# A change to a kernel

A Trainium2 kernel in raw Bass. Each change is traced through the code before it is run; then its result is given, and at the end why.

## The inputs

From the reference program:

~~~python
D_MODEL = 1024
BATCH = 1
SEQ = 128
DEPTH = 2
DEC_BATCH = 1
DEC_SEQ = 256
PAST_LEN = 128
GRID_W = 64
HEAD_DIM = 64
NA_HEADS = 6
NA_WIN_ROWS = 8
NA_WIN_COLS = 16
RET_HEADS = 6
RET_CHUNK = 128
DIFF_HEADS = 4
DIFF_D = 32
DIFF_DV = 64
NA_W = NA_HEADS * HEAD_DIM
RET_W = RET_HEADS * HEAD_DIM
DIFF_W = DIFF_HEADS * DIFF_DV
MIX_W = NA_W + RET_W + DIFF_W
IN_SPLITS = (NA_W, NA_W, NA_W, RET_W, RET_W, RET_W, RET_W, DIFF_W, DIFF_W, DIFF_W)
IN_COLS = sum(IN_SPLITS)
N_GROUPS = 4
EXPERTS_PER_GROUP = 8
N_EXPERTS = N_GROUPS * EXPERTS_PER_GROUP
TOP_K_IN_GROUP = 2
EXPERT_FF = 256
Q_BLOCK = 128
ROPE_BASE = 10000.0
LN_EPS = 1e-5
NEG_INF = -1e30
ALPHA = (2.0 * DEPTH) ** 0.25
BETA = (8.0 * DEPTH) ** -0.25
kernel_name = 'hybrid_na_retention_diffattn_hmoe_flow_step'
~~~

The reference program's inputs, by name, type and shape:

~~~text
x_prompt: float32 [1, 128, 1024]
x_sample: float32 [1, 256, 1024]
c: float32 [1, 1024]
cache_na_k: float32 [1, 2, 128, 6, 64]
cache_na_v: float32 [1, 2, 128, 6, 64]
state_ret: float32 [1, 2, 2, 6, 64, 64]
cache_diff_k: float32 [1, 2, 128, 4, 64]
cache_diff_v: float32 [1, 2, 128, 4, 64]
c_ctx: float32 [1024]
w_mod: float32 [2, 1024, 6144]
b_mod: float32 [2, 6144]
w_in: float32 [2, 1024, 3456]
na_rel_bias: float32 [2, 6, 15, 31]
ret_decay: float32 [2, 2, 6]
ret_gn_w: float32 [2, 384]
ret_gn_b: float32 [2, 384]
diff_lambda: float32 [2, 4, 32]
diff_norm_w: float32 [2, 256]
w_out: float32 [2, 1024, 1024]
ln1_w: float32 [2, 1024]
ln1_b: float32 [2, 1024]
router_group: float32 [2, 1024, 4]
router_expert: float32 [2, 1024, 32]
exp_w_gate: float32 [2, 32, 1024, 256]
exp_w_up: float32 [2, 32, 1024, 256]
exp_w_down: float32 [2, 32, 256, 1024]
ln2_w: float32 [2, 1024]
ln2_b: float32 [2, 1024]
~~~

## The kernel

This version passes the check below. Parts that the changes do not touch are left out, as marked.

~~~python
import math
from collections import deque
from contextlib import ExitStack
import numpy as np
import concourse.bass as bass
from concourse import mybir
F32 = mybir.dt.float32
I32 = mybir.dt.int32
U32 = mybir.dt.uint32
ALU = mybir.AluOpType
ACT = mybir.ActivationFunctionType
AX = mybir.AxisListType
P = 128
D = 1024
DEPTH = 2
CTX = 128
LAT = 256
TOKENS = CTX + LAT
TILES = TOKENS // P
CH = D // P
GRID_W = 64
HD = 64
NA_HEADS = 6
WIN_ROWS = 8
WIN_COLS = 16
RET_HEADS = 6
DIFF_HEADS = 4
DIFF_D = 32
NA_W = NA_HEADS * HD
RET_W = RET_HEADS * HD
DIFF_W = DIFF_HEADS * HD
# ... lines 32 to 34 left out
EXPERTS = GROUPS * PER_GROUP
# ... lines 36 to 40 left out
NA_SCALE = HD ** -0.5
RET_SCALE = HD ** -0.5
DIFF_SCALE = DIFF_D ** -0.5
# ... lines 44 to 46 left out
GPAIRS = PER_GROUP // 2
# ... lines 48 to 53 left out
UCOL = UNIT // CH
MOD_W = UNIT
# ... lines 56 to 59 left out
WIN = WIN_D + WIN_N + WIN_R
assert sum(w for _, w in WIN) == IN_COLS
# ... lines 62 to 66 left out
WORK = 0
HT = 0
NQT = 3072
NKT = NQT + 3 * TOKENS
RQT = NKT + 3 * 512
RKT = RQT + 3 * TOKENS
DQT = RKT + 3 * TOKENS
DKT = DQT + 2 * TOKENS
MODROW_E = 0
# ... lines 76 to 83 stand in the diff
ARENA = NKC + NA_W
C_NV, C_RK, C_RV, C_RG, C_DQ, C_DK, C_DV = 0, 384, 768, 1152, 1536, 1792, 2048
C_NAO, C_RETO, C_DIFFO = C_DK, C_RK, C_DQ
# ... lines 87 to 94 left out
K_ID, K_TRI, K_ONE, K_A, K_B = 0, 128, 256, 384, 512
# ... lines 96 to 126 left out
        for a, at in enumerate((pos // GRID_W, pos % GRID_W)):
# ... lines 128 to 150 left out
    k[:, K_16:K_16 + ROUNDS_MAX - 2] = PAIRS * np.arange(1, ROUNDS_MAX - 1)
    return k
def layer_constants():
# ... lines 154 to 162 stand in the diff
def front_order():
    jobs, drains, banks, order = [], [], [], []
    plain = []
    def job(kind, what, where, to=None):
        jobs.append((kind, what, where))
        plain.append(0)
        drains.append(to or ("act", "dve")[len(plain) % 2])
        banks.append(6 + (len(plain) - 1) % 2)
        order.append(("job", len(jobs) - 1))
    def mod(b, ch):
        jobs.append(("mod", b, ch))
        drains.append("act" if ch == CH - 1 else None)
# ... lines 175 to 185 left out
    job("ck", 0, None, "act")
    job("pT", 0, 3, "act")
    job("cdk", 0, None, "act")
    order.append(("lambda", 0))
    for n, (kind, b) in enumerate((("dqT", 0), ("dqT", 1), ("dkT", 0), ("dkT", 1))):
        job(kind, b, None, ("act", "dve")[n % 2])
    beside = [("pT", cb, 3 + cb // 2) for cb in range(1, 6)]
# ... lines 193 to 200 stand in the diff
        order.append(("att", u))
# ... lines 202 to 212 stand in the diff
        for x in late[:n]:
            mod(*x)
        late = late[n:]
        if step:
            order.append(step)
    return jobs, drains, banks, order
JOBS, DRAIN, BANK, FRONT = front_order()
DRAINED = {e: [sum(d == e for d in DRAIN[:n + 1]) for n in range(len(JOBS))] for e in ("act", "dve")}
JOB_NO = {k: n for n, k in enumerate(JOBS)}
# ... lines 222 to 224 left out
    kind, what, where = JOBS[j]
# ... lines 226 to 253 left out
        for unit in loads_of(l):
# ... lines 255 to 267 left out
IDX_BANK = (6, 7, 7, 7, 7)
def keys_of(tile):
    return P if tile == 0 else LAT + P
# ... lines 271 to 275 left out
        self.sem, self.step, self.start = sem, step, start
    def at(self, i, k):
        return i * self.step + (k + self.start)
# ... lines 279 to 281 left out
    def link(self, ins, wait=lambda eng, signal, value: eng.wait_ge(signal.sem, value)):
        self.n += 1
        ins.then_inc(self.links.sem, 1)
        wait(self.eng, self.links, self.links.at(self.i, self.n))
def build(nc, x_prompt, x_sample, c, cache_na_k, cache_na_v, state_ret, cache_diff_k, cache_diff_v, c_ctx,
# ... lines 287 to 292 left out
    modd = nc.dram_tensor("mod_rows", (DEPTH, MOD_BLOCKS - 1, 2, MOD_W), F32).ap()
    toeplitz = nc.dram_tensor("toeplitz", (DEPTH, 2, GRID_W, NA_HEADS * 6 * GRID_W), F32).ap()
    with ExitStack() as ctx:
        def sb(name, shape, dt=F32):
            return ctx.enter_context(nc.sbuf_tensor(name, shape, dt))
        def signal(name, step=0, start=0):
            s = Signal(ctx.enter_context(nc.semaphore(name)), step, start)
            if start:
                started.append(s)
            return s
# ... lines 303 to 311 left out
        na_vc = sb("na_vc", [P, NA_W])
        df_kc = sb("df_kc", [P, DIFF_W])
        df_vc = sb("df_vc", [P, DIFF_W])
        s0 = sb("s0", [P, 2, 3, HD])
        bias = sb("bias", [P, NA_HEADS, 6, GRID_W])
# ... lines 317 to 330 left out
        stats = sb("stats", [P, N_ATT, 6])
# ... lines 332 to 337 left out
        ps = ctx.enter_context(nc.psum_tensor("ps", [P, 8, 512], F32))
        ident = kc[:, K_ID:K_ID + P]
        ones = kc[:, K_ONE:K_ONE + P]
        def at(base, *dims):
            n = math.prod(dims)
            v = arena[:, base:base + n]
            if len(dims) == 2:
                return v.rearrange("p (a b) -> p a b", a=dims[0])
            if len(dims) == 3:
                return v.rearrange("p (a b c) -> p a b c", a=dims[0], b=dims[1])
            return v
        hT = at(HT, CH, TOKENS)
        nqT, nkT = at(NQT, 3, TOKENS), at(NKT, 3, 512)
        rqT, rkT = at(RQT, 3, TOKENS), at(RKT, 3, TOKENS)
        dqT, dkT = at(DQT, 2, TOKENS), at(DKT, 2, 512)
# ... lines 353 to 365 stand in the diff
        z = at(Z, D)
        gate2 = [bias[:, :, :, :].rearrange("p h r c -> p (h r c)")[:, k * D:(k + 1) * D] for k in range(2)]
        def row_tile(l, name, k):
            return gate2[k] if name == "gate2" else ring[:, SPOT[l, ("rows", name)][0], k * D:(k + 1) * D]
        h2, h2T = at(H2, TILES, D), at(H2T, CH, TOKENS)
# ... lines 371 to 428 left out
        job_ready = signal("job_ready", len(JOBS))
# ... lines 430 to 441 left out
        sct_ready, sc_ready = signal("sct_ready", 3), signal("sc_ready", 3)
        ret_ready, ret_done = signal("ret_ready", 3), signal("ret_done", 3)
# ... lines 444 to 450 stand in the diff
        mixT_act = signal("mixT_act", 2 * TILES)
        y_ready = signal("y_ready", TILES)
# ... lines 453 to 505 left out
        def wait_released(eng, l, unit):
# ... lines 507 to 509 left out
            elif kind in ("win", "mod"):
                eng.wait_ge(job_ready.sem, job_ready.at(l, LAST_JOB[unit] + 1))
# ... lines 512 to 526 left out
                eng.wait_ge(o_down.sem, o_down.at(items_before(eng, l + 1), 0))
        def wait_drained(eng, l, *whose):
            for e, done in (("act", job_act), ("dve", job_dve)):
# ... lines 530 to 535 stand in the diff
        def _(sp):
            for s in started:
                sp.sem_inc(s.sem, 1)
# ... lines 539 to 543 left out
            def load_rows(l, name):
                before = SPOT[l, ("rows", name)][2]
                wait_released(sp, *before)
                for k in range(2):
                    if name == "ln1":
                        src = (ln1_w, ln1_b)[k][l:l + 1]
                    else:
                        b = 1 if name in ROWS_LATE[1] else 2
                        c0 = D * ROWS_LATE[b].index(name)
                        src = modd[l, b - 1, k:k + 1, c0:c0 + D]
                    sp.dma_start(row_tile(l, name, k), src.to_broadcast([P, D])).then_inc(rows_in.sem, 16)
            def store_rows(l, b):
                wait_drained(sp, l, JOB_NO["mod", b, CH - 1])
# ... lines 557 to 560 left out
            def load_gate2(l):
                sp.wait_ge(negmax_ready.sem, negmax_ready.at(l, N_ATT))
                for k in range(2):
                    sp.dma_start(gate2[k], modd[l, 1, k:k + 1, D:2 * D].to_broadcast([P, D])).then_inc(gate2_in.sem, 16)
            def small_loads(l):
                n = [0]
                def load(dst, src):
                    n[0] += 1
                    sp.dma_start(dst, src).then_inc(small_in.sem, 16)
# ... lines 570 to 588 left out
            def bias_loads(l):
# ... lines 590 to 592 left out
                for half in range(2):
                    sp.dma_start(bias[64 * half:64 * half + 64, :, :, :].rearrange("p h r c -> p (h r c)"),
                                 toeplitz[one, half].rearrange("o p n -> (o p) n")).then_inc(bias_in.sem, 16)
            def load(l, unit):
# ... lines 597 to 600 left out
                if kind == "early" or kind == "mod":
                    layer, b, ch = (what[0], 0, what[1]) if kind == "early" else (l, *what)
                    dst = places_of_unit[place]
                    src = w_mod[layer, :, b * MOD_W:(b + 1) * MOD_W].rearrange("(p c) n -> p c n", p=P)[:, ch, :]
                elif kind == "win":
                    c, w = WIN[what[0]]
                    dst = places_of_unit[place].rearrange("p (c n) -> p c n", c=CH)[:, :, 0:w]
                    src = w_in[l, :, c:c + w].rearrange("(p c) n -> p c n", p=P)
                elif kind == "wout":
                    c = what[0] * UCOL
                    dst = places_of_unit[place].rearrange("p (c n) -> p c n", c=CH)
                    src = w_out[l, :, c:c + UCOL].rearrange("(c p) n -> p c n", p=P)
                else:
                    pair, part, which = what
                    dst, src = places_of_unit[place], expert_unit(l, 2 * pair + which, part)
                sp.dma_start(dst, src).then_inc(ring_full[place].sem, 16)
            def expert_unit(l, e, kind):
                w = (exp_w_gate, exp_w_up, exp_w_down)[kind]
                src = w.rearrange("l e (p c) n -> (l e) p (c n)", p=P)[bass.ds(l * EXPERTS + e, 1)]
# ... lines 620 to 672 left out
        def _(pe):
# ... lines 674 to 676 left out
            def unit(l, name):
                return place_of(l, name).rearrange("p (c n) -> p c n", c=CH)
# ... lines 679 to 707 left out
            def front_job(l, j):
# ... lines 709 to 730 left out
                elif kind == "pN":
                    if what == 0:
                        wait_drained(pe, l, JOB_NO["xT", where, 0], JOB_NO["xT", where, 1])
# ... lines 734 to 737 left out
                else:
# ... lines 739 to 743 left out
                    elif kind == "nkc":
                        wait_drained(pe, l, *[JOB_NO["pT", cb, 3 + cb // 2] for cb in (3, 4, 5)])
                        parts = [nkT[:, i, 0:P] for i in range(3)]
                    elif kind == "rkT":
                        wait_drained(pe, l, *[JOB_NO["pN", u, t] for u in (8, 9) for t in range(TILES)])
                        parts = [pn[:, i, C_RK + what * P:C_RK + (what + 1) * P] for i in range(TILES)]
                    else:
                        pe.wait_ge(rope_done.sem, rope_done.at(l, 2))
                        wait_drained(pe, l, JOB_NO["pN", 0, 0], JOB_NO["pN", 1, 0])
                        c0 = {"dqT": C_DQ, "dkT": C_DK}[kind] + what * P
# ... lines 754 to 756 left out
                mm.then_inc(job_ready.sem, 1)
            def half(h):
                return slice(64 * (h % 2), 64 * (h % 2) + 64)
            def ret_states(l):
                pe.wait_ge(kx_ready.sem, kx_ready.at(l, 1))
                pe.wait_ge(exp_done.sem, exp_done.at(l, N_ATT))
# ... lines 763 to 768 left out
            def ret_scores(l, t):
                b = 2 if t != 1 else 0
                if t == 0:
                    wait_drained(pe, l, *[JOB_NO["rkT", i, None] for i in range(3)], JOB_NO["pT", 11, 14], JOB_NO["pT", 10, 13])
# ... lines 773 to 781 left out
            def ret_out(l, t):
# ... lines 783 to 785 left out
                else:
                    pe.wait_ge(head_done.sem, head_done.at(l, N_ATT))
                for h in range(RET_HEADS):
                    cols = slice(h * HD, (h + 1) * HD)
# ... lines 790 to 799 left out
            def scores(l, u):
                kind, t, h = ATT[u]
                if u >= 2:
                    pe.wait_ge(exp_done.sem, exp_done.at(l, u - 1))
                if u == 0:
                    wait_drained(pe, l, *[JOB_NO[k, b, None] for k in ("dqT", "dkT") for b in range(2)], JOB_NO["cdk", 0, None])
                elif u == N_DIFF:
                    wait_drained(pe, l, JOB_NO["pT", 5, 5], JOB_NO["pT", 4, 5], JOB_NO["ck", 0, None])
# ... lines 808 to 815 stand in the diff
                        mm = pe.matmul(ps[:, 2 * (u % 2) + i, 0:n],
                                       dqT[at32:at32 + 32, h // 2, t * P:(t + 1) * P],
                                       dkT[at32:at32 + 32, h // 2, keys], start=True, stop=True)
# ... lines 819 to 833 stand in the diff
                pe.wait_ge(probsT_copied.sem, probsT_copied.at(l, u + 1))
                if u == 0:
# ... lines 836 to 854 stand in the diff
                    pe.wait_ge(diff_normed.sem, diff_normed.at(l, 1))
                    pe.wait_ge(job_act.sem, job_act.at(l, job_act.step))
# ... lines 857 to 865 stand in the diff
                if t == 0:
                    pe.wait_ge(ret_done.sem, ret_done.at(l, TILES))
                for u in range(OUT_UNITS):
                    name = ("wout", u)
                    if t == 0:
# ... lines 871 to 877 stand in the diff
                mm.then_inc(y_ready.sem, 1)
            def rows_logits(l, t):
# ... lines 880 to 1028 left out
            for l in range(DEPTH):
                pe.wait_ge(row_act.sem, row_act.at(l, 0))
                pe.wait_ge(row_dve.sem, row_dve.at(l, 0))
                for kind, i in FRONT:
                    if l == 0 and kind == "job" and i == JOB_NO["pN", 0, 0]:
                        early_mods(0, 0, CH)
                        early_columns(0)
                    if kind == "job":
                        front_job(l, i)
# ... lines 1038 to 1046 stand in the diff
                    elif kind == "scores":
                        ret_scores(l, i)
                    elif kind == "out":
# ... lines 1050 to 1077 left out
        def drain_to(kind, what, where):
            if kind == "pT":
                dst = nqT[:, what, :] if what < 3 else nkT[:, what - 3, 0:TOKENS] if what < 6 else rqT[:, what - 9, :]
                return TOKENS, dst
            if kind == "pN":
                c0, w = col_of_win(what), WIN[what][1]
# ... lines 1084 to 1091 left out
        def bank_4(b):
            return ps[:, b, :].rearrange("p (a t) -> p a t", a=4)
        def job_view(j, n, dst):
            src = ps[:, BANK[j], 0:n]
            return src.rearrange("p (a b) -> p a b", b=P) if len(dst.shape) == 3 else src
        @block.scalar
        def _(act):
# ... lines 1099 to 1102 left out
            def tables(l, part):
                if part == 0:
                    act.wait_ge(lg_a.sem, lg_a.at(l, 1))
                    act.activation(lg[:, 1], lg[:, 0], ACT.Exp, scale=-1.0).then_inc(lg_b.sem, 1)
                    act.wait_ge(lg_b.sem, lg_b.at(l, 1))
                    act.activation(lg[:, 2], lg[:, 1], ACT.Ln, bias=ones[:, 0:1]).then_inc(lg_b.sem, 1)
# ... lines 1109 to 1119 left out
                elif part == 2:
                    act.wait_ge(dec_exponent.sem, dec_exponent.at(l, 1))
                    act.activation(decay[:, :, :], decay[:, :, :], ACT.Exp).then_inc(tables_ready.sem, 1)
            def drain_job(l, j):
# ... lines 1124 to 1126 left out
                act.wait_ge(job_ready.sem, job_ready.at(l, j + 1))
                bank = ps[:, BANK[j], :]
                if kind == "mod":
                    act.activation(modrow_l[what - 1], bank, ACT.Copy).then_inc(job_act.sem, 1)
                elif kind == "xT":
                    if what == 0 and where == 0:
                        act.wait_ge(early_done.sem, early_done.at(l, 2))
                    k, cols = min(what, 1), slice(what * P, (what + 1) * P)
                    for i in range(4):
                        ch = 4 * where + i
                        ins = act.activation(hT[:, ch, cols], bank[:, i * P:(i + 1) * P], ACT.Identity,
                                             bias=modc[:, 0, ch, k:k + 1], scale=modc[:, 1, ch, k:k + 1])
                    ins.then_inc(job_act.sem, 1)
                else:
                    n, dst = drain_to(kind, what, where)
                    act.activation(dst, job_view(j, n, dst), ACT.Copy, scale=RET_SCALE if kind == "rkT" else 1.0)\
                        .then_inc(job_act.sem, 1)
            def early_rows(l):
                act.wait_ge(early_ready.sem, early_ready.at(l, CH))
                act.activation(modrow_e, ps[:, 1, :], ACT.Copy).then_inc(early_done.sem, 1)
            def early_columns(l):
                act.wait_ge(early_ready.sem, early_ready.at(l, CH + 1))
                cols = ps[:, 1, 0:4 * CH].rearrange("p (c s k) -> p s c k", s=2, k=2)
                act.activation(modc[:, 0], cols[:, 0], ACT.Copy)
                act.activation(modc[:, 1], cols[:, 1], ACT.Identity, bias=ones[:, 0:1]).then_inc(early_done.sem, 1)
            def exponentials(l, u):
                kind, t, h = ATT[u]
                n = keys_of(t)
                eb = (eb_n if kind == "na" else eb_d)[u % 2]
# ... lines 1156 to 1167 stand in the diff
                                             bias=stats[:, u, i:i + 1], scale=DIFF_SCALE,
                                             accum_out=stats[:, u, 2 + i:3 + i])
                    ins.then_inc(exp_done.sem, 1)
            def copy_probs_T(l, u):
                kind, t, h = ATT[u]
                n = keys_of(t)
# ... lines 1174 to 1182 stand in the diff
                    act.activation(pn[:, t, C_RG:C_RG + RET_W], pn[:, t, C_RG:C_RG + RET_W], ACT.Silu)\
                        .then_inc(swish_ready.sem, 1)
            def copy_rows_T(l, i):
                act.wait_ge(xt_ready.sem, xt_ready.at(l, 2 * i + 1))
                act.activation(xgT[i % 2][:, 0:4, :].rearrange("p a b -> p (a b)"), ps[:, 7, :], ACT.Copy)\
# ... lines 1188 to 1195 left out
            def rows_half(l, i):
# ... lines 1197 to 1199 left out
                act.activation(yb[i % 2][:, 0:512], ps[:, 5, :], ACT.Copy).then_inc(row_act.sem, 1)
            def item(l, i):
# ... lines 1202 to 1212 left out
                act.activation(yb[0][:, 0:512], ps[:, 5, :], ACT.Copy).then_inc(o_act.sem, 1)
            for l in range(DEPTH):
                if l == 0:
                    early_rows(0)
                    early_columns(0)
# ... lines 1218 to 1224 stand in the diff
                            copy_probs_T(l, i - 1)
                        if i < N_ATT:
                            exponentials(l, i)
                    elif kind == "lambda":
                        act.wait_ge(lam_dot.sem, lam_dot.at(l, 1))
                        act.activation(lam[:, 2:4], lam[:, 0:2], ACT.Exp).then_inc(lam_exp.sem, 1)
                    elif kind == "tables":
                        tables(l, i)
                    elif kind == "swish":
                        swish(l)
                one = bass.ds(l, 1)
# ... lines 1236 to 1242 stand in the diff
                    act.wait_ge(h2_ready.sem, h2_ready.at(l, t + 1))
                    if t == 0:
                        act.dma_start(h2d[0:1], h2[0:1, 0, :]).then_inc(h2_stored.sem, 16)
                    act.dma_start(h2d[1 + t * P:1 + (t + 1) * P], h2[:, t, :]).then_inc(h2_stored.sem, 16)
                    for b in range(1 if t == TILES - 1 else 2):
                        act.wait_ge(h2T_ready.sem, h2T_ready.at(l, 2 * t + b + 1))
                        act.activation(h2T[:, 4 * b:4 * b + 4, t * P:(t + 1) * P], bank_4(6 + b), ACT.Copy)\
# ... lines 1250 to 1255 left out
                act.activation(gtmp, gtmp, ACT.Exp).then_inc(gexp_done.sem, 1)
                act.wait_ge(gexp_in.sem, gexp_in.at(l, 2))
                act.activation(gst[:, 4, :], gst[:, 4, :], ACT.Exp).then_inc(gexp_done.sem, 1)
# ... lines 1259 to 1287 left out
        def _(dve):
# ... lines 1289 to 1293 left out
            def drain_job(l, j):
# ... lines 1295 to 1300 left out
                dve.wait_ge(job_ready.sem, job_ready.at(l, j + 1))
                if kind == "xT":
                    k, cols = min(what, 1), slice(what * P, (what + 1) * P)
# ... lines 1304 to 1308 left out
                else:
                    n, dst = drain_to(kind, what, where)
                    dve.tensor_copy(dst, job_view(j, n, dst)).then_inc(job_dve.sem, 1)
            def lambdas(l, chain):
                dve.wait_ge(small_in.sem, small_in.at(l, small_in.step))
                chain.link(dve.tensor_tensor(lamt[:, :, :], lamp[:, 0::2, :], lamp[:, 1::2, :], ALU.mult))
                dve.tensor_reduce(lam[:, 0:2], lamt[:, :, :], AX.X, ALU.add).then_inc(lam_dot.sem, 1)
# ... lines 1316 to 1338 left out
            def rotate(l, t, chain):
                wait_drained(dve, l, JOB_NO["pN", 0, t], JOB_NO["pN", 1, t])
# ... lines 1341 to 1346 left out
                for xx in range(2):
                    src = halves[:, :, 1 - xx, :].rearrange("p (g a) d -> p g a d", a=2)
                    dst = swh[:, :, xx, :].rearrange("p (g a) d -> p g a d", a=2)
# ... lines 1350 to 1355 left out
            def heads(v):
                return v.rearrange("p (h d) -> p h d", d=HD)
            def over(v, n):
# ... lines 1359 to 1365 stand in the diff
                                            over(kdec[:, a, :], HD), ALU.mult)
                ins.then_inc(kx_ready.sem, 1)
            def ret_states(l, chain):
                dve.wait_ge(state_ready.sem, state_ready.at(l, 1))
                dve.tensor_copy(sctx.rearrange("p a b c -> p (a b c)"), ps[:, 1, 0:6 * HD])
# ... lines 1371 to 1373 left out
                dve.tensor_tensor(snew.rearrange("p a b c -> p (a b c)"), snew.rearrange("p a b c -> p (a b c)"),
                                  ps[:, 0, 0:6 * HD], ALU.add).then_inc(state_done.sem, 1)
# ... lines 1376 to 1386 left out
            def add_up(l, t, chain):
                out = pn[:, t, C_RETO:C_RETO + RET_W]
                dve.wait_ge(ret_ready.sem, ret_ready.at(l, t + 1))
                if t == 0:
                    dve.tensor_copy(out, ps[:, 4, 0:RET_W]).then_inc(ret_done.sem, 1)
                else:
# ... lines 1393 to 1399 left out
                    dve.tensor_tensor(out, rt[:, 0, :], ps[:, 4, 0:RET_W], ALU.add).then_inc(ret_done.sem, 1)
# ... lines 1401 to 1406 left out
                chain.link(dve.tensor_reduce(sums, heads(sq_r), AX.X, ALU.add))
                dve.tensor_scalar(norm_s[:, 2, t * RET_HEADS:(t + 1) * RET_HEADS], sums, 1.0 / HD, LN_EPS,
                                  ALU.mult, ALU.add).then_inc(ret_var.sem, 1)
            def maxima(l, u, chain):
                kind, t, h = ATT[u]
# ... lines 1412 to 1433 stand in the diff
            def after_exp(l, u, chain):
# ... lines 1435 to 1459 stand in the diff
            def diff_moments(l, chain):
                for t in range(TILES):
                    o = pn[:, t, C_DIFFO:C_DIFFO + DIFF_W]
                    chain.link(dve.tensor_tensor(sq_d, o, o, ALU.mult))
                    chain.link(dve.tensor_reduce(diff_s[:, 0, t * DIFF_HEADS:(t + 1) * DIFF_HEADS],
                                                 heads(sq_d), AX.X, ALU.add))
# ... lines 1466 to 1480 left out
            def mixed_rows(l, t, chain):
# ... lines 1482 to 1496 left out
                if t == TILES - 1:
                    dve.wait_ge(h2T_ready.sem, h2T_ready.at(l, 2 * TILES))
                    dve.tensor_copy(h2T[:, 4:8, t * P:], bank_4(7)).then_inc(h2T_dve.sem, 1)
# ... lines 1500 to 1582 left out
            def indices(l, k):
                a, b = IDX_STEPS[k]
                dve.wait_ge(idx_ready.sem, idx_ready.at(l, k + 1))
                cols = slice(2 * a, 2 * b)
                for w in range(2):
                    hp, src = halves(IDX_BANK[k], a % GPAIRS, b - a, w)
# ... lines 1589 to 1591 left out
                for w in range(2):
                    hp, src = halves(IDX_BANK[k], a % GPAIRS, b - a, w)
# ... lines 1594 to 1610 left out
            def item(l, o0, i):
# ... lines 1612 to 1622 left out
                for w in range(2):
                    hp, src = halves(7, 0, 1, w)
# ... lines 1625 to 1627 left out
                for w in range(2):
                    hp, src = halves(7, 0, 1, w)
# ... lines 1630 to 1638 left out
                dve.tensor_copy(yb[0][:, 512:D], ps[:, 6, :]).then_inc(o_dve.sem, 1)
            for l in range(DEPTH):
                chain = Chain(dve, dve_link, l)
# ... lines 1642 to 1648 stand in the diff
                    elif kind == "lambda":
                        lambdas(l, chain)
                    elif kind == "att":
                        if i < N_ATT:
# ... lines 1653 to 1657 left out
                    elif kind == "dmom":
                        dve.wait_ge(head_done.sem, head_done.at(l, N_DIFF))
# ... lines 1660 to 1720 left out
        def _(pool):
# ... lines 1722 to 1752 left out
            def fetch(l, i):
# ... lines 1754 to 1756 left out
                pool.indirect_dma_start(xr[i % 2], None, h2d, bass.IndirectOffsetOnAxis(ap=idxu[:, 2 * i + 1:2 * i + 2], axis=0),
                                        bounds_check=TOKENS, oob_is_err=False).then_inc(xr_in[i % 2].sem, 16)
# ... lines 1759 to 1764 left out
            def item(l, i):
                wait_alone(pool, o_known, o_known.at(i, 1))
                wait_alone(pool, xt_ready, xt_ready.at(l, 2 * PAIRS))
                pool.indirect_dma_start(xr[0], None, h2d, bass.IndirectOffsetOnAxis(ap=oidxu[:, 1:2], axis=0),
                                        bounds_check=TOKENS, oob_is_err=False).then_inc(o_xr_in.sem, 16)
# ... lines 1770 to 1775 left out
            for l in range(DEPTH):
# ... lines 1777 to 1780 left out
                wait_drained(pool, l, JOB_NO["pN", 1, 0], JOB_NO["pN", 2, 0])
# ... lines 1782 to 1796 left out
                wait_drained(pool, l, JOB_NO["nkc", 0, None], JOB_NO["pN", 6, 0], JOB_NO["pN", 7, 0])
# ... lines 1798 to 1803 left out
                for t in range(TILES):
                    own = slice(t * RET_HEADS, (t + 1) * RET_HEADS)
# ... lines 1806 to 1814 left out
                    pool.tensor_tensor(r, r, pn[:, t, C_RG:C_RG + RET_W], ALU.mult).then_inc(ret_normed.sem, 1)
# ... lines 1816 to 1833 left out
                        item(l, i)
                for t in range(TILES):
# ... lines 1836 to 1842 stand in the diff
        'w_out', 'ln1_w', 'ln1_b', 'router_group', 'router_expert', 'exp_w_gate', 'exp_w_up', 'exp_w_down',
        'ln2_w', 'ln2_b']
_OUTS = [(1, CTX, D), (1, LAT, D), (1, DEPTH, CTX, NA_HEADS, HD), (1, DEPTH, CTX, NA_HEADS, HD),
         (1, DEPTH, 2, RET_HEADS, HD, HD), (1, DEPTH, CTX, DIFF_HEADS, 2 * DIFF_D), (1, DEPTH, CTX, DIFF_HEADS, HD)]
def kernel(**inputs):
# ... lines 1848 to 1854 left out
    for name, a in given.items():
        arrays[f"in_{name}"] = a
        args.append(nc.dram_tensor(f"in_{name}", a.shape, mybir.dt.from_np(a.dtype), kind="ExternalInput").ap())
    for i, shape in enumerate(_OUTS):
        args.append(nc.dram_tensor(f"out_{i}", shape, F32, kind="ExternalOutput").ap())
# ... lines 1860 to 1862 left out
~~~

## The check

Each version is built for the chip and then run in the instruction-level simulator with its race detector on. The run must end, and the outputs must be finite and agree with the reference within bounds. A version can fail by a data race, a semaphore race, a deadlock, NaN or inf, wrong values, a read of memory that it has not written, or a refusal by the build. The simulator fills memory that was never written with NaN and refuses most reads of bytes that still belong to an earlier tile.

## Change 1, to the kernel above

~~~diff
--- before.py
+++ after.py
@@ -76,8 +76,10 @@
 MODROW_L = (DQT, DQT + 512)
 ROPE_T = RQT
 EB_D, PT_D = RQT, RQT + 4 * TOKENS
-EB_N, PT_N = DQT, DQT + 2 * TOKENS
+EB_N = (DQT, RQT)
+PT_N = (DQT + 2 * TOKENS, RQT + 2 * TOKENS)
 SQ_D = DQT + 4 * TOKENS
+KX = NQT
 PN = DKT + 2 * 512
 PN_W = 2304
 NKC = PN + 3 * PN_W
@@ -154,9 +156,10 @@
     lam = [0.8 - 0.6 * math.exp(-0.3 * l) for l in range(DEPTH)]
     return np.array([[v, 1.0 - v] for v in lam], np.float32)
 MIX_BANK = (6, 2, 6)
+MIX_BLOCKS = ((3, 4, 5), (6, 7))
 ATT = [("diff", t, h) for t in (1, 2, 0) for h in range(DIFF_HEADS)]
 N_DIFF = len(ATT)
-ATT += [("na", t, h) for t in (1, 2, 0) for h in range(NA_HEADS)]
+ATT += [("na", t, h) for t in (1, 2, 0) for h in range(0, NA_HEADS, 2)]
 N_ATT = len(ATT)
 ROWS_LATE = {1: ("gate1", "shift2"), 2: ("scale2", "gate2")}
 ROW_FILLS = ("gate1", "shift2", "ln1", "scale2")
@@ -193,8 +196,8 @@
     beside += [("pN", u, t) for u in (6, 7) for t in range(TILES)] + [("nkc", 0, None)]
     assert len(beside) == N_DIFF
     beside += [("pN", u, t) for u in range(8, 13) for t in range(TILES)]
-    beside += [("pT", 9, 13), ("pT", 10, 13), ("pT", 11, 14)]
-    assert len(beside) == N_ATT
+    each = [1] * N_DIFF + [2] * 6 + [1] * 3
+    assert len(beside) == sum(each) and len(each) == N_ATT
     extra = {N_DIFF + 2: ("dmom", 0), N_DIFF + 3: ("tables", 0), N_DIFF + 4: ("tables", 1), N_DIFF + 5: ("tables", 2),
              N_DIFF + 6: ("tables", 3)}
     for u in range(N_ATT + 2):
@@ -202,11 +205,17 @@
         if u in extra:
             order.append(extra[u])
         if u < N_ATT:
-            job(*beside[u])
+            for x in beside[:each[u]]:
+                job(*x)
+            beside = beside[each[u]:]
+        else:
+            job("pT", 9 + u - N_ATT, 13)
+            if u == N_ATT:
+                order.append(("kx", 0))
     late = [(b, ch) for b in range(1, MOD_BLOCKS) for ch in range(CH)]
-    order.append(("kx", 0))
     for b in range(3):
         job("rkT", b, None, "act")
+    job("pT", 11, 14)
     order.append(("swish", 0))
     for n, step in ((4, ("states", 0)), (2, ("scores", 0)), (2, ("scores", 1)), (0, ("out", 0)), (3, ("scores", 2)),
                     (0, ("out", 1)), (3, ("out", 2)), (len(late), None)):
@@ -353,13 +362,13 @@
         modrow_e, modrow_l = at(MODROW_E, 512), [at(i, 512) for i in MODROW_L]
         pn = at(PN, TILES, PN_W)
         nkc = at(NKC, NA_W)
-        kx = at(WORK, 4, RET_W)
+        kx = at(KX, 4, RET_W)
         scb = [at(WORK + 1536, RET_HEADS, P), at(WORK + 768, RET_HEADS, P)]
         rt = at(WORK, 2, RET_W)
         snew = at(WORK + 2304, 2, 3, HD)
         sctx = at(WORK + 2688, 2, 3, HD)
         eb_d, pT_d = [at(EB_D + 768 * i, 2, TOKENS) for i in range(2)], [at(PT_D + TOKENS * i, 3, P) for i in range(2)]
-        eb_n, pT_n = [at(EB_N + TOKENS * i, 1, TOKENS) for i in range(2)], [at(PT_N + TOKENS * i, 3, P) for i in range(2)]
+        eb_n, pT_n = [at(i, 2, TOKENS) for i in EB_N], [at(i, 2, TOKENS) for i in PT_N]
         sq_d, sq_r = at(SQ_D, DIFF_W), at(WORK, RET_W)
         mixT = at(MIXT, CH, TOKENS)
         lnw, lnb = at(LNW, D), at(LNB, D)
@@ -444,7 +453,7 @@
         ret_var, ret_normed = signal("ret_var", TILES), signal("ret_normed", TILES)
         diff_var, diff_normed = signal("diff_var", 1), signal("diff_normed", 1)
         scores_ready, negmax_ready = signal("scores_ready", N_ATT), signal("negmax_ready", N_ATT)
-        exp_done, diffs_ready = signal("exp_done", N_ATT), signal("diffs_ready", N_DIFF)
+        exp_done, probs_ready = signal("exp_done", N_ATT), signal("probs_ready", N_ATT)
         probsT_ready, probsT_copied = signal("probsT_ready", N_ATT), signal("probsT_copied", N_ATT)
         head_ready, head_done = signal("head_ready", N_ATT), signal("head_done", N_ATT)
         mixT_ready = signal("mixT_ready", 2 * TILES)
@@ -530,6 +539,8 @@
                 own = [DRAINED[e][j] for j in whose if DRAIN[j] == e]
                 if own:
                     eng.wait_ge(done.sem, done.at(l, max(own)))
+        def values_bank(u):
+            return 2 * ((u + 1) % 2)
         def cross_bank(t, w):
             return t - 1 if w else 5
         @block.sync
@@ -808,8 +819,10 @@
                 keys = slice(0, P) if t == 0 else slice(P, 512)
                 n = keys_of(t)
                 if kind == "na":
-                    mm = pe.matmul(ps[:, 2 * (u % 2), 0:n], nqT[half(h), h // 2, t * P:(t + 1) * P],
-                                   nkT[half(h), h // 2, keys], start=True, stop=True)
+                    pe.wait_ge(head_done.sem, head_done.at(l, u - 2))
+                    for w in range(2):
+                        mm = pe.matmul(ps[:, 2 * (u % 2) + w, 0:n], nqT[half(w), h // 2, t * P:(t + 1) * P],
+                                       nkT[half(w), h // 2, keys], start=True, stop=True)
                 else:
                     for i in range(2):
                         at32 = 64 * (h % 2) + 32 * i
@@ -819,15 +832,19 @@
                 mm.then_inc(scores_ready.sem, 1)
             def probs_T(l, u):
                 kind, t, h = ATT[u]
+                pe.wait_ge(probs_ready.sem, probs_ready.at(l, u + 1))
                 if kind == "na":
-                    pe.wait_ge(exp_done.sem, exp_done.at(l, u + 1))
+                    pe.wait_ge(probsT_copied.sem, probsT_copied.at(l, u))
+                    if u == N_DIFF:
+                        pe.wait_ge(head_done.sem, head_done.at(l, u))
+                    for w in range(2):
+                        for i in range(keys_of(t) // P):
+                            mm = pe.transpose(ps[:, 4 + w, i * P:(i + 1) * P], eb_n[u % 2][:, w, i * P:(i + 1) * P], ident)
                 else:
-                    pe.wait_ge(diffs_ready.sem, diffs_ready.at(l, u + 1))
-                if u >= 2:
-                    pe.wait_ge(head_done.sem, head_done.at(l, u - 1))
-                eb = (eb_n if kind == "na" else eb_d)[u % 2]
-                for i in range(keys_of(t) // P):
-                    mm = pe.transpose(ps[:, 4 + u % 2, i * P:(i + 1) * P], eb[:, 0, i * P:(i + 1) * P], ident)
+                    if u >= 2:
+                        pe.wait_ge(head_done.sem, head_done.at(l, u - 1))
+                    for i in range(keys_of(t) // P):
+                        mm = pe.transpose(ps[:, 4 + u % 2, i * P:(i + 1) * P], eb_d[u % 2][:, 0, i * P:(i + 1) * P], ident)
                 mm.then_inc(probsT_ready.sem, 1)
             def values(l, u):
                 kind, t, h = ATT[u]
@@ -836,19 +853,31 @@
                     wait_drained(pe, l, *[JOB_NO["pN", 2, i] for i in range(TILES)])
                 elif u == N_DIFF:
                     wait_drained(pe, l, *[JOB_NO["pN", i, j] for i in (6, 7) for j in range(TILES)])
-                pT = (pT_n if kind == "na" else pT_d)[u % 2]
-                cols = slice(h * HD, (h + 1) * HD)
-                c0 = C_NV if kind == "na" else C_DV
-                own = slice(c0 + h * HD, c0 + (h + 1) * HD)
-                cache = na_vc if kind == "na" else df_vc
-                vs = [pn[:, 0, own]] if t == 0 else [pn[:, 1, own], pn[:, 2, own], cache[:, cols]]
-                for i, v in enumerate(vs):
-                    mm = pe.matmul(ps[:, 4 + u % 2, TOKENS:TOKENS + HD], pT[:, i, :], v,
-                                   start=(i == 0), stop=(i == len(vs) - 1))
+                if kind == "na":
+                    if u + 1 < N_ATT:
+                        pe.wait_ge(probs_ready.sem, probs_ready.at(l, u + 2))
+                    for i in range(keys_of(t) // P):
+                        for w in range(2):
+                            cols = slice((h + w) * HD, (h + w + 1) * HD)
+                            own = slice(C_NV + cols.start, C_NV + cols.stop)
+                            v = pn[:, 0, own] if t == 0 else na_vc[:, cols] if i == 2 else pn[:, 1 + i, own]
+                            mm = pe.matmul(ps[half(w), values_bank(u), TOKENS:512], v, pT_n[u % 2][:, w, i * P:(i + 1) * P],
+                                           start=(i == 0), stop=(i == keys_of(t) // P - 1))
+                else:
+                    cols = slice(h * HD, (h + 1) * HD)
+                    own = slice(C_DV + h * HD, C_DV + (h + 1) * HD)
+                    vs = [pn[:, 0, own]] if t == 0 else [pn[:, 1, own], pn[:, 2, own], df_vc[:, cols]]
+                    for i, v in enumerate(vs):
+                        mm = pe.matmul(ps[:, 4 + u % 2, TOKENS:TOKENS + HD], pT_d[u % 2][:, i, :], v,
+                                       start=(i == 0), stop=(i == len(vs) - 1))
                 mm.then_inc(head_ready.sem, 1)
             def mix_block(ch, t):
-                c0 = C_NAO + ch * P if ch < 3 else C_RETO + (ch - 3) * P if ch < 6 else C_DIFFO + (ch - 6) * P
+                c0 = C_RETO + (ch - 3) * P if ch < 6 else C_DIFFO + (ch - 6) * P
                 return pn[:, t, c0:c0 + P]
+            def mixed(ch, t):
+                if ch < 3:
+                    return pn[:, t, C_NAO + ch * P:C_NAO + (ch + 1) * P]
+                return mixT[:, ch, t * P:(t + 1) * P]
             def mix_T(l, t):
                 pe.wait_ge(ret_normed.sem, ret_normed.at(l, t + 1))
                 if t == 0:
@@ -857,9 +886,9 @@
                     pe.wait_ge(job_dve.sem, job_dve.at(l, job_dve.step))
                 if t == 2:
                     pe.wait_ge(mixT_act.sem, mixT_act.at(l, 2))
-                for b in range(2):
-                    for i in range(4):
-                        mm = pe.transpose(ps[:, MIX_BANK[t] + b, i * P:(i + 1) * P], mix_block(4 * b + i, t), ident)
+                for b, blocks in enumerate(MIX_BLOCKS):
+                    for i, ch in enumerate(blocks):
+                        mm = pe.transpose(ps[:, MIX_BANK[t] + b, i * P:(i + 1) * P], mix_block(ch, t), ident)
                     mm.then_inc(mixT_ready.sem, 1)
             def out_proj(l, t):
                 pe.wait_ge(mixT_act.sem, mixT_act.at(l, 2 * t + 2))
@@ -871,7 +900,7 @@
                         full(pe, l, name)
                     for ch in range(CH):
                         mm = pe.matmul(ps[:, 2 * t + u // 2, (u % 2) * UCOL:(u % 2 + 1) * UCOL],
-                                       mixT[:, ch, t * P:(t + 1) * P], unit(l, name)[:, ch, :],
+                                       mixed(ch, t), unit(l, name)[:, ch, :],
                                        start=(ch == 0), stop=(ch == CH - 1))
                     if t == TILES - 1 and u < OUT_UNITS - 1:
                         mm.then_inc(wout_used.sem, 1)
@@ -1038,9 +1067,11 @@
                     elif kind == "att":
                         if i < N_ATT:
                             scores(l, i)
+                        if N_DIFF + 1 < i <= N_ATT:
+                            probs_T(l, i - 1)
                         if i >= 2:
                             values(l, i - 2)
-                        if 1 <= i <= N_ATT:
+                        if 1 <= i <= N_DIFF + 1:
                             probs_T(l, i - 1)
                     elif kind == "states":
                         ret_states(l)
@@ -1156,12 +1187,12 @@
                 act.wait_ge(negmax_ready.sem, negmax_ready.at(l, u + 1))
                 if u >= 2:
                     act.wait_ge(probsT_ready.sem, probsT_ready.at(l, u - 1))
-                if kind == "na" and t:
-                    act.activation(eb[:, 0, 0:n], eb[:, 0, 0:n], ACT.Exp, bias=stats[:, u, 0:1],
-                                   accum_out=stats[:, u, 2:3]).then_inc(exp_done.sem, 1)
-                elif kind == "na":
-                    act.activation(eb[:, 0, 0:n], ps[:, 2 * (u % 2), 0:n], ACT.Exp, bias=stats[:, u, 0:1],
-                                   scale=NA_SCALE, accum_out=stats[:, u, 2:3]).then_inc(exp_done.sem, 1)
+                if kind == "na":
+                    for w in range(2):
+                        src = eb[:, w, 0:n] if t else ps[:, 2 * (u % 2) + w, 0:n]
+                        ins = act.activation(eb[:, w, 0:n], src, ACT.Exp, bias=stats[:, u, w:w + 1],
+                                             scale=1.0 if t else NA_SCALE, accum_out=stats[:, u, 2 + w:3 + w])
+                    ins.then_inc(exp_done.sem, 1)
                 else:
                     for i in range(2):
                         ins = act.activation(eb[:, i, 0:n], ps[:, 2 * (u % 2) + i, 0:n], ACT.Exp,
@@ -1174,9 +1205,11 @@
                 act.wait_ge(probsT_ready.sem, probsT_ready.at(l, u + 1))
                 if u >= 2:
                     act.wait_ge(head_ready.sem, head_ready.at(l, u - 1))
-                pT = (pT_n if kind == "na" else pT_d)[u % 2]
-                act.activation(pT.rearrange("p a b -> p (a b)")[:, 0:n], ps[:, 4 + u % 2, 0:n], ACT.Copy)\
-                    .then_inc(probsT_copied.sem, 1)
+                if kind == "na":
+                    dst, src = pT_n[u % 2][:, :, 0:n], ps[:, 4:6, 0:n]
+                else:
+                    dst, src = pT_d[u % 2].rearrange("p a b -> p (a b)")[:, 0:n], ps[:, 4 + u % 2, 0:n]
+                act.activation(dst, src, ACT.Copy).then_inc(probsT_copied.sem, 1)
             def swish(l):
                 wait_drained(act, l, *[JOB_NO["pN", u, t] for u in (11, 12) for t in range(TILES)])
                 for t in range(TILES):
@@ -1218,7 +1251,7 @@
                 for kind, i in FRONT:
                     if kind == "job":
                         if i == JOB_NO["pT", 9, 13]:
-                            act.wait_ge(head_ready.sem, head_ready.at(l, N_DIFF))
+                            act.wait_ge(head_ready.sem, head_ready.at(l, N_ATT - 1))
                         drain_job(l, i)
                     elif kind == "att":
                         if 1 <= i <= N_ATT:
@@ -1236,7 +1269,8 @@
                 for t in range(TILES):
                     for b in range(2):
                         act.wait_ge(mixT_ready.sem, mixT_ready.at(l, 2 * t + b + 1))
-                        act.activation(mixT[:, 4 * b:4 * b + 4, t * P:(t + 1) * P], bank_4(MIX_BANK[t] + b), ACT.Copy)\
+                        c0, n = MIX_BLOCKS[b][0], len(MIX_BLOCKS[b])
+                        act.activation(mixT[:, c0:c0 + n, t * P:(t + 1) * P], bank_4(MIX_BANK[t] + b)[:, 0:n, :], ACT.Copy)\
                             .then_inc(mixT_act.sem, 1)
                 act.wait_ge(results_out.sem, results_out.at(l, results_out.step))
                 for t in range(TILES):
@@ -1359,7 +1393,7 @@
                 return v.unsqueeze(2).to_broadcast([P, v.shape[1], n])
             def kx_of(l):
                 wait_drained(dve, l, *[JOB_NO["pN", u, t] for u in range(8, 13) for t in range(TILES)])
-                dve.wait_ge(job_ready.sem, job_ready.at(l, JOB_NO["pT", 11, 14] + 1))
+                dve.wait_ge(job_ready.sem, job_ready.at(l, JOB_NO["pT", 9, 13] + 1))
                 dve.wait_ge(kdec_scaled.sem, kdec_scaled.at(l, 1))
                 for i, (t, a) in enumerate(((1, 0), (2, 1), (0, 0), (0, 1))):
                     ins = dve.tensor_tensor(heads(kx[:, i, :]), heads(pn[:, t, C_RK:C_RK + RET_W]),
@@ -1412,22 +1446,22 @@
                 n = keys_of(t)
                 eb = eb_n[u % 2]
                 dve.wait_ge(scores_ready.sem, scores_ready.at(l, u + 1))
+                b = 2 * (u % 2)
                 if kind == "na" and t:
                     dve.wait_ge(bias_masked.sem, bias_masked.at(l, 4))
                     dve.wait_ge(probsT_ready.sem, probsT_ready.at(l, u - 1))
                     b0 = 2 - 2 * (t - 1)
-                    dve.scalar_tensor_tensor(eb[:, 0, 0:LAT], ps[:, 2 * (u % 2), 0:LAT], NA_SCALE,
-                                             bias[:, h, b0:b0 + 4, :].rearrange("p a b -> p (a b)"), ALU.mult, ALU.add)
-                    chain.link(dve.tensor_scalar(eb[:, 0, LAT:n], ps[:, 2 * (u % 2), LAT:n], NA_SCALE, None, ALU.mult))
-                    chain.link(dve.tensor_reduce(stats[:, u, 1:2], eb[:, 0, 0:n], AX.X, ALU.max))
-                    dve.tensor_scalar(stats[:, u, 0:1], stats[:, u, 1:2], -1.0, None, ALU.mult)\
+                    dve.scalar_tensor_tensor(eb[:, :, 0:LAT], ps[:, b:b + 2, 0:LAT], NA_SCALE,
+                                             bias[:, h:h + 2, b0:b0 + 4, :].rearrange("p h r c -> p h (r c)"), ALU.mult, ALU.add)
+                    chain.link(dve.tensor_scalar(eb[:, :, LAT:n], ps[:, b:b + 2, LAT:n], NA_SCALE, None, ALU.mult))
+                    chain.link(dve.tensor_reduce(stats[:, u, 4:6], eb[:, :, 0:n], AX.X, ALU.max))
+                    dve.tensor_scalar(stats[:, u, 0:2], stats[:, u, 4:6], -1.0, None, ALU.mult)\
                         .then_inc(negmax_ready.sem, 1)
                 elif kind == "na":
-                    chain.link(dve.tensor_reduce(stats[:, u, 1:2], ps[:, 2 * (u % 2), 0:n], AX.X, ALU.max))
-                    dve.tensor_scalar(stats[:, u, 0:1], stats[:, u, 1:2], -NA_SCALE, None, ALU.mult)\
+                    chain.link(dve.tensor_reduce(stats[:, u, 4:6], ps[:, b:b + 2, 0:n], AX.X, ALU.max))
+                    dve.tensor_scalar(stats[:, u, 0:2], stats[:, u, 4:6], -NA_SCALE, None, ALU.mult)\
                         .then_inc(negmax_ready.sem, 1)
                 else:
-                    b = 2 * (u % 2)
                     chain.link(dve.tensor_reduce(stats[:, u, 4:6], ps[:, b:b + 2, 0:n], AX.X, ALU.max))
                     dve.tensor_scalar(stats[:, u, 0:2], stats[:, u, 4:6], -DIFF_SCALE, None, ALU.mult)\
                         .then_inc(negmax_ready.sem, 1)
@@ -1435,25 +1469,28 @@
                 kind, t, h = ATT[u]
                 n = keys_of(t)
                 dve.wait_ge(exp_done.sem, exp_done.at(l, u + 1))
+                chain.link(dve.reciprocal(stats[:, u, 4:6], stats[:, u, 2:4]))
                 if kind == "na":
-                    chain.link(dve.reciprocal(stats[:, u, 3:4], stats[:, u, 2:3]))
+                    for w in range(2):
+                        e = eb_n[u % 2][:, w, 0:n]
+                        ins = dve.tensor_scalar(e, e, stats[:, u, 4 + w:5 + w], None, ALU.mult)
+                    ins.then_inc(probs_ready.sem, 1)
                     return
                 e = eb_d[u % 2]
-                chain.link(dve.reciprocal(stats[:, u, 4:6], stats[:, u, 2:4]))
                 if u == 0:
                     dve.wait_ge(lam_ready.sem, lam_ready.at(l, 1))
                 dve.tensor_scalar(e[:, 0, 0:n], e[:, 0, 0:n], stats[:, u, 4:5], None, ALU.mult)
                 chain.link(dve.tensor_scalar(stats[:, u, 5:6], stats[:, u, 5:6], lam[:, 4:5], None, ALU.mult))
                 dve.scalar_tensor_tensor(e[:, 0, 0:n], e[:, 1, 0:n], stats[:, u, 5:6], e[:, 0, 0:n],
-                                         ALU.mult, ALU.add).then_inc(diffs_ready.sem, 1)
+                                         ALU.mult, ALU.add).then_inc(probs_ready.sem, 1)
             def head_out(l, u):
                 kind, t, h = ATT[u]
                 dve.wait_ge(head_ready.sem, head_ready.at(l, u + 1))
                 if kind == "na":
                     if t == 0 and h == 0:
                         dve.wait_ge(diff_out.sem, diff_out.at(l, diff_out.step))
-                    dve.tensor_scalar(pn[:, t, C_NAO + h * HD:C_NAO + (h + 1) * HD], ps[:, 4 + u % 2, TOKENS:TOKENS + HD],
-                                      stats[:, u, 3:4], None, ALU.mult).then_inc(head_done.sem, 1)
+                    dve.tensor_copy(pn[:, t, C_NAO + h * HD:C_NAO + (h + 2) * HD], ps[:, values_bank(u), TOKENS:512])\
+                        .then_inc(head_done.sem, 1)
                 else:
                     dve.tensor_copy(pn[:, t, C_DIFFO + h * HD:C_DIFFO + (h + 1) * HD], ps[:, 4 + u % 2, TOKENS:TOKENS + HD])\
                         .then_inc(head_done.sem, 1)
@@ -1642,7 +1679,7 @@
                 for kind, i in FRONT:
                     if kind == "job":
                         if i == JOB_NO["pT", 9, 13]:
-                            dve.wait_ge(head_ready.sem, head_ready.at(l, N_DIFF))
+                            dve.wait_ge(head_ready.sem, head_ready.at(l, N_ATT - 1))
                         drain_job(l, i)
                     elif kind == "rope":
                         rotate(l, i, chain)
@@ -1836,7 +1873,7 @@
                     pool.wait_ge(var2.sem, var2.at(l, t + 1))
                     power(ln_s[:, t, 15:16], ln_s[:, t, 14:15], 1).then_inc(rstd2.sem, 1)
                 assert chain.n == POOL_LINKS, chain.n
-DVE_LINKS = 197
+DVE_LINKS = 173
 POOL_LINKS = 19
 _INS = ['x_prompt', 'x_sample', 'c', 'cache_na_k', 'cache_na_v', 'state_ret', 'cache_diff_k', 'cache_diff_v', 'c_ctx',
         'w_mod', 'b_mod', 'w_in', 'na_rel_bias', 'ret_decay', 'ret_gn_w', 'ret_gn_b', 'diff_lambda', 'diff_norm_w',
~~~

### Trace

1. The diff, in order.
- Arena: `EB_N`, `PT_N` become pairs of bases; `KX = NQT`.
- `MIX_BLOCKS` is added; NA units become head pairs, so `N_DIFF` = 12 and `N_ATT` = 21.
- `front_order`: two jobs a step for u = 12..17; `pT 9`, `pT 10` at u = 21, 22; `kx` after `pT 9`; `pT 11` after `rkT`.
- Views: `kx`, `eb_n`, `pT_n`.
- `diffs_ready` becomes `probs_ready`, now for every unit; `values_bank` is new.
- PE: `scores`, `probs_T`, `values`, `mix_T`, `out_proj`, and the order inside an `att` step.
- ACT: `exponentials`, `copy_probs_T`, the guard before `pT 9`, mixT copies.
- DVE: `kx_of`, `maxima`, `after_exp`, `head_out`, the same guard, `DVE_LINKS`.

2. Arena numbers. NQT 3072, NKT 4224, RQT 5760, RKT 6912, DQT 8064, DKT 8832, PN 9856. `eb_n[0]` = 8064..8832, `pT_n[0]` = 8832..9600, `eb_n[1]` = 5760..6528, `pT_n[1]` = 6528..7296. `SQ_D` = 9600..9856 is clear of all four. `eb_d[0]` = 5760..6528, `eb_d[1]` = 6528..7296, `pT_d` = 7296..8064. `kx` = 3072..4608. Nothing grows past `ARENA`.

3. Does `eb_n[0]` at u = 12 overwrite live dqT? Its first write waits `scores_ready.at(l, 13)`, and PE completes matmuls in program order by the Trainium skill on TensorE, so scores 0..11 have read dqT and dkT. `pT_n[0]` waits the later `probsT_ready` 13. At u = 13, `eb_n[1]` lies on `eb_d[0]`, last used by unit 10; `probsT_ready.at(l, u - 1)` = 12 means units 0..11 are transposed. `pT_n[1]` lies on `eb_d[1]`, unit 11, covered likewise.

4. Can rqT land on live NA buffers? `pT 9`, `10`, `11` write 5760..6912, and rkT starts at 6912, inside `pT_n[1]`. The last odd unit is 19. Both engines execute `head_ready.at(l, N_ATT - 1)` = 20 before `pT 9`, so values 0..19 are finished. Among the later writes of the front order `pT_n[0]`, unit 20, meets only `modrow_l`; its drain needs a mod job that PE issues after `values(20)`.

5. `kx` on nqT and the first block of nkT: `kx_of` waits for job `pT 9`, which PE runs after `scores(20)`, the last reader. hT is still read by `pT 10` and `11`, but kx is no longer there. `sctx` waits `state_ready`, incremented after `pT 11` in PE order. `tables` part 3 comes at step 18, before step 21.

6. Job counts: 27 remaining `beside` entries against 12 + 12 + 3 = 27; both asserts hold. Keys `("pT", 9, 13)`, `("pT", 10, 13)`, `("pT", 11, 14)` survive. NA values need the `pN` jobs of units 6 and 7; they are among the first 12 steps, before step 14.

7. PSUM for NA. Scores of u use banks 2(u%2) and the next; `values(u)` uses bank 2((u+1)%2), columns 384..511, the first score bank of u+1. Could it collide with readers of scores u+1? `values` waits `probs_ready.at(l, u + 2)`, set after `exp_done` of u+1, so DVE and ACT have finished that bank. `first_mm` clearing bits there harms no open group. `scores(u+3)` reuses the bank after `head_done.at(l, u+1)`, that is head_out of u.
The last trip: `values(20)` writes bank 2, where `head_out(18)` read. No `scores(21)` exists to wait. It waits `probsT_copied` 21, which follows `probs_T(20)`, which follows `after_exp(20)`. The DVE `att` middle lines are left out; with the step order that `values(i-2)` implies, `head_out(18)` in step 20 precedes `after_exp(20)` on the strict FIFO.

8. Two accumulation groups share that bank: `ps[half(w), ...]`, partitions 0..63 and 64..127. The Trainium skill on PSUM makes the zero region bank × written quadrants, so interleaved `start` flags are independent. Both use all 128 rows, hence one row tile and different column tiles. In `scores`, the halves are different row tiles but write different banks.

9. Banks 4 and 5. `probs_T(12)` waits `head_done` 12, covering values of units 10 and 11 there. Each later one waits `probsT_copied.at(l, u)`, so the copy of `ps[:, 4:6, 0:n]` is over. The later `ret_states` in banks 0 and 1 waits `kx_ready`, behind `head_out(19)` (bank 0) on DVE. `ret_scores(0)` in bank 2 must follow `head_out(20)`. It waits for `pT 10` and `pT 11`, which are four jobs apart and so drain on one engine. Counting 6 xT, 9 pN, 7 others and 27 beside, `pT 10` is job 51, odd, hence DVE, after step 22. Some of that count rests on lines left out (175 to 185), so this is probable rather than shown.

10. Deadlock by hand, step 13: PE runs scores(13), values(11), then probs_T(12); its wait on `head_done` 12 needs `values(11)`, already issued. Step 14: scores(14) needs `head_done` 12; probs_T(13) needs `probs_ready` 14 and copy 12; values(12) needs `probs_ready` 14. DVE does maxima(14), head_out(12), after_exp(14); ACT copy(13), exp(14). No cycle. Step 21: probs_T(20), values(19) need after_exp(20) and copy(19), both ahead of the `pT 9` guards. Step 22 needs copy(20), also ahead of it.

11. Values. Scores give heads h and h+1; Exp uses bias column w and sums to 2+w; the reciprocals go to 4:6 through a link; eb is scaled before transposition. `lhsT` = v [keys, 64] and rhs = pT [keys, queries] give [feature, query], already transposed. `head_out` stores a pair at `C_NAO + h * HD`, h = 0, 2, 4, which `mixed(ch, t)` reads as ch = 0, 1, 2. Key blocks follow tile 1, tile 2, cache. For t = 0 scale and bias are both NA_SCALE; otherwise eb is already scaled and 1.0 is used.

12. Operand legality: `scalar_tensor_tensor` has one PSUM input and one SBUF tensor input, shapes [P, 2, 256] on both sides. All writes are fp32. GpSimd gains no PSUM operand. The two-instruction `after_exp` increments on the last one, on a FIFO engine.

13. Links: old NA had 12×2 + 6 + 18 = 48; new has 6×2 + 3 + 9 = 24. 197 − 24 = 173, as declared. `gate2` overwrites bias only after `negmax_ready` 21.

14. Late NAO read. `out_proj` now reads pn where formerly `mix_T` was the last reader. head_out of all units is covered by `head_done.at(l, N_ATT)` in `ret_out`. Do h2 or z overwrite pn rows 1 or 2 while `out_proj` still reads them? The bases `H2`, `Z`, `MIXT` are in lines left out; the printed lines show no overlap, and this stays open.

15. Weighing: every printed hazard closes. The riskiest new access is `values` into the next unit's score bank, closed by `probs_ready.at(l, u + 2)` and `head_done.at(l, u - 2)`. The remaining doubts are the unseen bases of step 14 and the drain parity of step 9, either of which would be a data race. The forecast is a pass.

Verdict before the run: it passes the check (chance of passing: 75 in 100).

### Result

The version passed the check. It also gave the right result on a Trainium2 chip.

## Why change 1 passed

A near version deadlocked:

~~~text
DeadlockException: Deadlock detected!
simulate(): machine quiescent with 33 timeline(s) still parked — deadlock:
  core 0 I-138: parked on SemWait { wait: SyncWait { sync_type: semaphore, id: 140, ant_name: Some("job_ready"), wait_mode: sem_ge_imm, wait_value: Some(37), wait_reg: None }, receive_overhead_ns: 0 }
  core 0 I-1491: parked on SemWait { wait: SyncWait { sync_type: semaphore, id: 173, ant_name: Some("head_done"), wait_mode: sem_ge_imm, wait_value: Some(12), wait_reg: None }, receive_overhead_ns: 29 }
[cut]
~~~

From that version to this one:

~~~diff
--- before.py
+++ after.py
@@ -1068,9 +1068,9 @@
                         if i < N_ATT:
                             scores(l, i)
-                        if i > N_DIFF and 1 <= i <= N_ATT:
+                        if N_DIFF + 1 < i <= N_ATT:
                             probs_T(l, i - 1)
                         if i >= 2:
                             values(l, i - 2)
-                        if 1 <= i <= N_DIFF:
+                        if 1 <= i <= N_DIFF + 1:
                             probs_T(l, i - 1)
                     elif kind == "states":
~~~

The place most easily broken is step 13 of the front order, where NA units take over from diff units. `probs_T(12)` has u == N_DIFF and waits `head_done.at(l, u)`, which is 12 in layer 0. The twelfth increment comes from `head_out` of unit 11, which first waits `head_ready` 12, the increment of `values(11)`. PE issues its own stream in order, so `values(11)` must stand before that wait.

This version's two conditions ensure it: `N_DIFF + 1 < i` is false at 13 and `i <= N_DIFF + 1` is true, so PE issues `scores(13)`, `values(11)`, `probs_T(12)`. From 14 on, `probs_T(i - 1)` precedes `values(i - 2)`; `values(12)` needs `probs_ready` 14, which does not depend on PE work behind it.

In the near version `i > N_DIFF` already holds at 13, so `probs_T(12)` comes first and its wait stands ahead of the instruction that would satisfy it. I-1491 in the message, parked on `head_done` at 12, is likely that wait; the message names no engine. The `job_ready` 37 wait is likely a consequence of PE stopping.

The deciding rule comes from the code: a wait must not stand, on one in-order queue, ahead of work its increment needs. The chip result was given for this version; the near version on a chip is not run.

The trace in hindsight. Step 10 decided it: it walked step 13 and noted that the `head_done` 12 wait of `probs_T(12)` is met because `values(11)` is "already issued", which is the order the near version reversed. The recount agrees: 12 + 9 units, 27 jobs, 48 links falling to 24, 197 − 24 = 173.

Steps 7 and 10 assume the DVE order within `att`, whose lines are partly left out. Step 9's job 51 rests partly on left-out lines and step 14 leaves the bases `H2`, `Z` and `MIXT` open; the passing run shows no race from either in the simulator, and the chip gave the right result.

To carry over. When a software-pipelined loop changes the order of two stages on one engine, walk the switchover trip: for each wait there, trace its increment back and check that no producer stands later on the same queue.
